# A change to a kernel

A Trainium2 kernel in Tile. Each change is traced through the code before it is run; then its result is given, and at the end why.

## The inputs

From the reference program:

~~~python
D_MODEL = 1024
BATCH = 1
SEQ = 2048
DEPTH = 1
CONV_CH = D_MODEL
CONV_K = 3
GMLP_CH = D_MODEL
GMLP_GROUPS = 8
GMLP_GROUP_CH = GMLP_CH // GMLP_GROUPS
CHUNK = 128
MEM_LEN = 256
XA_HEADS = 4
XA_HEAD_DIM = D_MODEL // XA_HEADS
XA_WIDTH = XA_HEADS * XA_HEAD_DIM
N_BRANCH = 3
W_IN_SIZES = (CONV_CH, CONV_CH, CONV_CH, GMLP_CH, GMLP_CH, XA_WIDTH, N_BRANCH * D_MODEL)
W_IN_COLS = sum(W_IN_SIZES)
W_IN_SPLITS = tuple(int(s) for s in np.cumsum(W_IN_SIZES)[:-1])
N_EXPERTS = 32
TOP_K = 4
D_FF = D_MODEL
SWIGLU_LIMIT = 7.0
SWIGLU_ALPHA = 1.702
LN_EPS = 1e-5
DEEPNORM_ALPHA = (2 * DEPTH) ** 0.25
DEEPNORM_BETA = (8 * DEPTH) ** -0.25
kernel_name = "hybrid_conv_gmlp_xattn_moe_deepnorm"
_first_inputs = setup_inputs
_narrow_inputs = setup_inputs
~~~

The reference program's inputs, by name, type and shape:

~~~text
x: float32 [1, 2048, 1024]
mem: float32 [1, 256, 1024]
w_in: float32 [1, 1024, 9216]
b_gate: float32 [1, 3072]
conv_w: float32 [1, 3, 1024]
gmlp_ws: float32 [1, 8, 128, 128]
gmlp_b: float32 [1, 8, 128]
gmlp_ln_g: float32 [1, 1024]
gmlp_ln_b: float32 [1, 1024]
mem_ln_g: float32 [1, 1024]
mem_ln_b: float32 [1, 1024]
w_kv: float32 [1, 1024, 2048]
w_conv_proj: float32 [1, 1024, 1024]
w_gmlp_proj: float32 [1, 1024, 1024]
w_xa_proj: float32 [1, 1024, 1024]
w_out: float32 [1, 1024, 1024]
ln1_g: float32 [1, 1024]
ln1_b: float32 [1, 1024]
w_router: float32 [1, 1024, 32]
b_router: float32 [1, 32]
w_gate_up: float32 [1, 32, 1024, 2048]
b_gate_up: float32 [1, 32, 2048]
w_down: float32 [1, 32, 1024, 1024]
b_down: float32 [1, 32, 1024]
ln2_g: float32 [1, 1024]
ln2_b: float32 [1, 1024]
~~~

## The kernel

This version passes the check below. Parts that the changes do not touch are left out, as marked.

~~~python
from contextlib import ExitStack
import concourse.bass as bass
import concourse.tile as tile
from concourse import mybir
from concourse.bass import ds
from concourse.masks import make_identity
from concourse._compat import with_exitstack
F32 = mybir.dt.float32
F32R = mybir.dt.float32r
BF16 = mybir.dt.bfloat16
I32 = mybir.dt.int32
U32 = mybir.dt.uint32
# ... lines 13 to 15 left out
PSUM = bass.MemoryType.PSUM
P = 128
D = 1024
KT = D // P
SEQ = 2048
TC = 512
NCHUNK = SEQ // TC
# ... lines 23 to 28 left out
UC = 256
NU = D // UC
# ... lines 31 to 33 left out
DUMMY = P
NROW = SEQ + DUMMY
LW = 32
LU = SEQ // P + 1
LSH = 12
NBLK = SEQ * TOPK // P + NE
CAPS = (552, 532, 476, 460, 416, 372, 344, 332, 324, 308, 304, 300, 288, 284, 272, 260,
        216, 212, 208, 196, 188, 188, 184, 176, 176, 160, 112, 104, 96, 80, 64, 52)
HALF = NE // 2
ORDER = tuple(r for i in range(HALF) for r in (NE - 1 - i, i))
COL_CB, COL_CC, COL_CH, COL_GU, COL_GV, COL_Q, COL_G = (i * D for i in range(7))
class Kern:
    def __init__(self, ctx, tc, a, out, dbg=None):
        self.ctx, self.tc, self.nc, self.a, self.out, self.dbg = ctx, tc, tc.nc, a, out, dbg or {}
        self.items = []
        self.bg = []
        self.scat = None
    def split(self, hi, lo, src):
# ... lines 52 to 58 stand in the diff
            self.nc.sync.dma_start(raw, src.rearrange("(k p) c -> p k c", p=P))
        return raw
    def half_unit(self):
        i, self.nhalf = self.nhalf, (self.nhalf + 1) % self.whalves
        wp, tag, bufs = (self.wp, "", 3) if i < 3 else (self.wp2, "2", self.whalves - 3)
        hi = wp.tile([P, KT // 2, UC], F32R, tag="whi" + tag, name="whi", bufs=bufs)
        lo = wp.tile([P, KT // 2, UC], F32R, tag="wlo" + tag, name="wlo", bufs=bufs)
        return hi, lo
    def split_half(self, raw, q):
        hi, lo = self.half_unit()
        self.split(hi, lo, raw[:, q * 4 : q * 4 + 4, :])
        return hi, lo
    def item(self, src, pe, epi=None, split=None):
        self.items.append((src, pe, epi, split or self.split_half))
    def run_items(self):
        items, self.items = self.items, []
        n = len(items)
        raws, parts = {}, {}
        wi = [i for i in range(n) if items[i][0] is not None]
        nl = ns = 0
        def load(upto):
            nonlocal nl
            while nl < min(upto, len(wi)):
                raws[wi[nl]] = self.load_unit(items[wi[nl]][0])
                nl += 1
# ... lines 84 to 102 stand in the diff
                self.bg.pop(0)()
            if items[i][2] is not None:
                items[i][2](ps)
    def mm_ch(self, parts, xh, xl, n, name="mm"):
        ps = self.pp.tile([P, 2, 512], F32, tag="mm", name=name)
        te = self.nc.tensor
        for q in range(2):
            hi, lo = parts[q]
            for ct in range(2):
                cs = slice(ct * P, ct * P + P)
                for k in range(4):
# ... lines 114 to 117 left out
                    te.matmul(o, hi[:, k, cs], xh[:, kk, :], start=first, stop=False)
                    te.matmul(o, hi[:, k, cs], xl[:, kk, :], start=False, stop=False)
                    te.matmul(o, lo[:, k, cs], xh[:, kk, :], start=False, stop=last)
        return ps
    def mm_tok(self, parts, xh, xl, name="mt"):
        ps = self.pp.tile([P, TT, UC], F32, tag="mm", name=name)
        te = self.nc.tensor
        for q in range(2):
            hi, lo = parts[q]
            for t in range(TT):
                tsl = slice(t * P, t * P + P)
# ... lines 129 to 137 left out
    def rstd(self, pool, v, n, name):
        ve = self.nc.vector
        hv = pool.tile([P, n], F32, tag=f"hv{n}", name="hv_" + name, bufs=2)
        ve.tensor_scalar(hv, v, EPS, None, ALU.add)
# ... lines 142 to 144 left out
        ve.tensor_scalar(y.bitcast(I32), s.bitcast(I32), -1.0, float(0x5F3759DF), ALU.mult, ALU.add)
        ve.tensor_scalar(hv, hv, -0.5, None, ALU.mult)
        for _ in range(3):
            ve.tensor_tensor(s, y, y, ALU.mult)
            ve.tensor_tensor(s, s, hv, ALU.mult)
            ve.scalar_tensor_tensor(y, s, 1.5, y, ALU.add, ALU.mult)
        return y
    def ln_stats(self, pool, x, mv, name):
        ve = self.nc.vector
# ... lines 154 to 157 left out
    def ln_affine(self, x, mean, rs, g, b):
        ve = self.nc.vector
        ve.scalar_tensor_tensor(x, x, mean, g, ALU.subtract, ALU.mult)
        ve.scalar_tensor_tensor(x, x, rs, b, ALU.mult, ALU.add)
# ... lines 162 to 165 left out
        self.bgate = cp.tile([P, 3 * KT], F32, name="bgate")
        self.convw = cp.tile([P, 3, KT], F32, name="convw")
        self.gam = cp.tile([P, KT], F32, name="gam")
        self.bet = cp.tile([P, KT], F32, name="bet")
        for j in range(3):
            nc.gpsimd.dma_start(self.convw[:, j, :], a["conv_w"][0, j].rearrange("(k p) -> p k", p=P), allow_slow_non_contiguous=True)
        nc.gpsimd.dma_start(self.bgate, a["b_gate"][0].rearrange("(k p) -> p k", p=P), allow_slow_non_contiguous=True)
        nc.gpsimd.dma_start(self.gam, a["gmlp_ln_g"][0].rearrange("(k p) -> p k", p=P), allow_slow_non_contiguous=True)
        nc.gpsimd.dma_start(self.bet, a["gmlp_ln_b"][0].rearrange("(k p) -> p k", p=P), allow_slow_non_contiguous=True)
# ... lines 175 to 181 stand in the diff
        self.ident = self.cp.tile([P, P], F32, name="ident")
# ... lines 183 to 188 stand in the diff
            self.pp = c2.enter_context(tc.tile_pool(name="pp", bufs=3, space=PSUM))
            self.pt = c2.enter_context(tc.tile_pool(name="pt", bufs=2, space=PSUM))
            self.wst = pa.tile([P, 2, KT, P], F32R, name="wst")
            self.b2 = pa.tile([P, KT, P], F32, name="b2")
            self.halo = pa.tile([P, KT, 2], F32, name="halo")
            self.bst = pa.tile([3 * NE, D], F32R, name="bst")
            self.gtt = pa.tile([3 * NE, TC], F32R, name="gtt")
            self.wr = pa.tile([P, KT, 2, NE], F32R, name="wr")
            self.brt = pa.tile([P, NE], F32, name="brt")
# ... lines 198 to 207 left out
            while self.bg:
                self.bg.pop(0)()
        with ExitStack() as c3:
            self.moe(c3)
# ... lines 212 to 217 left out
    def tr_psum(self, name):
        return self.pt.tile([P, 512], F32, tag="tr", name=name)
    def load_x(self, c):
        self.xm = self.pa.tile([P, TT, D], F32, tag="big", name="xm")
        for t in range(TT):
            row = c * TC + t * P
            self.nc.gpsimd.dma_start(self.xm[:, t, :], self.a["x"][0, row : row + P, :])
    def x_transpose(self, k):
        pt = self.tr_psum("xT")
        for t in range(TT):
            self.nc.tensor.transpose(pt[:, t * P : t * P + P], self.xm[:, t, k * P : k * P + P], self.ident)
        self.split(self.xh[:, k, :], self.xl[:, k, :], pt)
    def setup_tasks(self):
        nc, a, pa = self.nc, self.a, self.pa
        te, ve, se, gp = nc.tensor, nc.vector, nc.scalar, nc.gpsimd
        S = {}
        def load_mem():
            S["m"] = pa.tile([P, TT, D], F32, tag="Bh", name="mr")
            gp.dma_start(S["m"][:, 0:2, :], a["mem"][0].rearrange("(t p) d -> p t d", p=P))
# ... lines 237 to 244 left out
        def mem_tr():
            mt = pa.tile([P, 2, KT, MEM], F32R, tag="M", name="memT")
            self.mth, self.mtl = mt[:, 0], mt[:, 1]
            for k in range(0, KT, 2):
                pt = self.tr_psum("mT")
                for j in range(2):
                    for t in range(2):
                        te.transpose(pt[:, j * MEM + t * P : j * MEM + t * P + P], S["m"][:, t, (k + j) * P : (k + j) * P + P], self.ident)
                self.split(self.mth[:, k : k + 2, :], self.mtl[:, k : k + 2, :], pt.rearrange("p (j m) -> p j m", j=2))
# ... lines 254 to 256 left out
        def load_ws():
            S["w"] = pa.tile([P, KT, P], F32, tag="t4", name="wsr", bufs=2)
            gp.dma_start(S["w"], a["gmlp_ws"][0].rearrange("g t s -> t g s"))
            gp.affine_select(S["w"], S["w"], [[0, KT], [-1, P]], ALU.is_ge, 0.0, base=0, channel_multiplier=1)
            wrt = S["wr"] = pa.tile([P, KT, NE], F32, tag="u", name="wrt", bufs=1)
            gp.dma_start(wrt, a["w_router"][0].rearrange("(k p) e -> p k e", p=P))
            self.bcast_row(self.brt, a["b_router"][0])
        def ws_tr():
            self.split(self.wr[:, :, 0, :], self.wr[:, :, 1, :], S["wr"])
            S["f"] = pa.tile([P, KT, P], F32, tag="t4", name="wsf", bufs=2)
            for g in range(0, KT, 4):
                pt = self.tr_psum("wsT")
                for j in range(4):
                    te.transpose(pt[:, j * P : j * P + P], S["w"][:, g + j, :], self.ident)
                se.activation(S["f"][:, g : g + 4, :], pt.rearrange("p (g t) -> p g t", g=4), AF.Copy)
            self.split(self.wst[:, 0], self.wst[:, 1], S["f"])
            S["gb"] = pa.tile([P, KT, P], F32, tag="acc", name="gb")
            gp.dma_start(S["gb"], a["gmlp_b"][0].rearrange("g t -> (g t)").partition_broadcast(P))
        def ws_sum():
            ones = pa.tile([P, P], F32, tag="u", name="ones", bufs=1)
            ve.memset(ones, 1.0)
            for g in range(0, KT, 4):
                pr = self.tr_psum("rs")
                te.matmul(pr, ones, S["f"][:, g : g + 4, :].rearrange("p g t -> p (g t)"), start=True, stop=True)
                for j in range(4):
                    ve.scalar_tensor_tensor(self.b2[:, g + j, :], pr[:, j * P : j * P + P], self.bet[:, g + j : g + j + 1], S["gb"][:, g + j, :], ALU.mult, ALU.add)
        def load_bias():
            bd = S["bd"] = pa.tile([3 * NE, D], F32, tag="t4", name="bd", bufs=2)
            for i in range(3):
                gp.dma_start(bd[i * NE : i * NE + NE, :], a["b_down"][0])
        def bias():
            bd = S["bd"]
            se.activation(self.bst, bd, AF.Copy)
            mid = slice(NE, 2 * NE)
            bl = pa.tile([3 * NE, D], F32, tag="t4", name="bl", bufs=2)
# ... lines 292 to 294 left out
    def setup_items(self):
        nc, a, pa = self.nc, self.a, self.pa
        te, se = nc.tensor, nc.scalar
# ... lines 298 to 302 left out
        for which in range(2):
            for j in range(NU):
                c0 = which * D + j * UC
                self.item(a["w_kv"][0][:, c0 : c0 + UC], lambda w: self.mm_ch(w, self.mth, self.mtl, MEM), kv_epi(which, j))
        wq = {}
        def q_tr(h):
            def pe(raws):
                raw = raws[0]
                t = wq[h] = pa.tile([P, 2, 2, D], F32R, tag=("big", "M")[h % 2], name="wqT")
                for d in range(2):
                    for c4 in range(2):
                        pt = self.tr_psum("wqT")
                        for j in range(4):
                            te.transpose(pt[:, j * P : j * P + P], raw[:, c4 * 4 + j, d * P : d * P + P], self.ident)
                        cs = slice(c4 * 512, c4 * 512 + 512)
                        self.split(t[:, 0, d, cs], t[:, 1, d, cs], pt)
# ... lines 319 to 321 left out
        def q_mm(h):
            t = wq.pop(h)
            for c4 in range(2):
                stage = pa.tile([P, 4, HD], F32, tag="t4", name="mstage", bufs=2)
                for c2 in range(2):
                    ps = self.pp.tile([P, 2, 512], F32, tag="mm", name="mq")
                    for j in range(2):
                        c = c4 * 4 + c2 * 2 + j
                        o = ps[:, j, :HD]
                        cs = slice(c * P, c * P + P)
                        for d in range(2):
                            kk = 2 * h + d
                            te.matmul(o, t[:, 0, d, cs], self.kth[:, kk, :], start=d == 0, stop=False)
                            te.matmul(o, t[:, 0, d, cs], self.ktl[:, kk, :], start=False, stop=False)
                            te.matmul(o, t[:, 1, d, cs], self.kth[:, kk, :], start=False, stop=d == 1)
                    se.activation(stage[:, c2 * 2 : c2 * 2 + 2, :], ps[:, :, :HD], AF.Copy, scale=HD ** -0.5)
                nc.gpsimd.dma_start(self.md[c4 * 512 : c4 * 512 + 512, h * HD : h * HD + HD].rearrange("(k p) c -> p k c", p=P), stage)
        for h in range(HEADS):
            self.item(a["w_in"][0][:, COL_Q + h * HD : COL_Q + h * HD + HD], q_tr(h), None, split=lambda raw, q: raw)
        def v_pe(j):
            def pe(parts):
                for h2 in range(2):
                    stage = pa.tile([P, 4, UC], F32, tag="t4", name="vstage", bufs=2)
                    hi, lo = parts[h2]
                    for hh in range(2):
                        h = 2 * h2 + hh
                        ps = self.pp.tile([P, 2, 512], F32, tag="mm", name="mvv")
                        for mt in range(2):
                            o = ps[:, mt, :UC]
                            ms = slice(mt * P, mt * P + P)
# ... lines 352 to 357 left out
                        se.activation(stage[:, 2 * hh : 2 * hh + 2, :], ps[:, :, :UC], AF.Copy)
                    nc.gpsimd.dma_start(self.vd[h2 * 512 : h2 * 512 + 512, j * UC : j * UC + UC].rearrange("(k p) c -> p k c", p=P), stage)
# ... lines 360 to 362 left out
        for j in range(NU):
            self.item(a["w_xa_proj"][0][:, j * UC : j * UC + UC], v_pe(j))
    def routing_init(self):
        nc, tc, cp = self.nc, self.tc, self.cp
        gp, ve = nc.gpsimd, nc.vector
        self.lists = tc.dram_tile([NE * P * LW, 2], I32, name="lists")
        pa = self.pa
        lt = pa.tile([P, NE // 2, LU, 2], I32, tag="t4", name="lt", bufs=2)
        gp.memset(lt, 0.0)
        gp.iota(lt[:, :, :, 0], [[0, NE // 2], [0, LU]], base=SEQ, channel_multiplier=1)
        lv = self.lists.rearrange("(e p t) w -> p e (t w)", e=NE, p=P)
        for h in range(2):
            gp.dma_start(lv[:, h * NE // 2 : (h + 1) * NE // 2, : 2 * LU], lt.rearrange("p e t w -> p e (t w)"))
# ... lines 376 to 382 stand in the diff
        self.ones_b = cp.tile([P, P], BF16, name="ones_b")
        ve.memset(self.ones_b, 1.0)
        gp.affine_select(self.lower, self.ones_b, [[1, P]], ALU.is_gt, 0.0, base=0, channel_multiplier=-1)
        self.pad = cp.tile([P, 1], F32, name="pad")
        self.cum = cp.tile([P, NE], F32, name="cum")
        ve.memset(self.cum, 0.0)
    def router(self, t, th, tl):
        nc = self.nc
        te, ve = nc.tensor, nc.vector
# ... lines 392 to 401 left out
        ve.tensor_tensor(lg, ps[:, :NE], self.brt, ALU.add)
        ve.tensor_tensor(lg, ps[:, NE : 2 * NE], lg, ALU.add)
# ... lines 404 to 406 left out
        ve = self.nc.vector
# ... lines 408 to 411 left out
    def route_tasks(self, c, ts):
        nc, sm = self.nc, self.sm
        te, ve, se, gp = nc.tensor, nc.vector, nc.scalar, nc.gpsimd
        n, t0 = len(ts), ts[0]
        sl = slice(t0, t0 + n)
        S = {}
        def choose():
            gt = S["gt"] = sm.tile([P, n, TOPK], F32, tag="gt", name="gt")
            ve.tensor_tensor(gt, self.v8[:, sl, :TOPK], self.v8[:, sl, 0:1].to_broadcast([P, n, TOPK]), ALU.subtract)
            se.activation(gt, gt, AF.Exp)
# ... lines 422 to 431 left out
            ve.tensor_reduce(sel, eq.rearrange("p t k e -> p t e k"), AX.X, ALU.add)
            ve.tensor_copy(selb, sel.rearrange("p t e -> p (t e)"))
            for t in range(n):
                ve.tensor_copy(cumb[:, t * NE : t * NE + NE], self.cum)
                ve.tensor_tensor(self.cum, self.cum, sel[:, t, :], ALU.add)
        def place():
            eq, gt = S["eq"], S["gt"]
            ps = self.tr_psum("pos")
# ... lines 440 to 447 left out
            ve.tensor_reduce(pf, pq, AX.X, ALU.add)
# ... lines 449 to 455 left out
            ve.tensor_reduce(sg, gt, AX.X, ALU.add)
# ... lines 457 to 459 left out
            gp.iota(ent[:, :, :, 0], [[P, n], [0, TOPK]], base=c * TC + t0 * P, channel_multiplier=1)
            for t in range(n):
                for k in range(TOPK):
                    gp.memset(self.pad, 0.0)
                    i = gp.indirect_dma_start(
                        out=self.lists[:], out_offset=bass.IndirectOffsetOnAxis(ap=dst[:, t, k : k + 1], axis=0),
                        in_=ent[:, t, k, :], in_offset=None)
                    if self.scat is not None:
# ... lines 468 to 475 left out
            ve.tensor_reduce(g, pq.rearrange("p t k e -> p t e k"), AX.X, ALU.add)
            se.activation(gs[:, :, 0, :].bitcast(F32R), g, AF.Copy)
            ve.tensor_copy(gs[:, :, 1, :], gs[:, :, 0, :])
            ve.tensor_tensor(gs[:, :, 2, :], g, gs[:, :, 0, :], ALU.subtract)
        def spread():
            gs = S["gs"]
            pt = self.tr_psum("gT")
            for t in range(n):
                te.transpose(pt[: 3 * NE, t * P : t * P + P], gs[:, t].rearrange("p h e -> p (h e)"), self.ident)
            se.activation(self.gtt[:, t0 * P : (t0 + n) * P], pt[: 3 * NE, : n * P], AF.Copy)
        return [choose, place, spread]
    def yacc_init(self, c, t, r):
        nc = self.nc
        for q in range(2):
            ps = self.tr_psum("gb")
            nc.tensor.matmul(ps, self.gtt[:, t * P : t * P + P], self.bst[:, q * 512 : q * 512 + 512], start=True, stop=True)
# ... lines 492 to 498 stand in the diff
        cp = self.cp
        cb = sm.tile([P, NE], BF16, tag="cb", name="cb")
        ve.tensor_copy(cb, self.cum)
        ps = self.tr_psum("cnt")
        te.matmul(ps[:, :NE], self.ones_b, cb, start=True, stop=True)
        cnt = cp.tile([P, NE], F32, name="cnt")
        ve.tensor_copy(cnt, ps[:, :NE])
        key = cp.tile([P, NE], F32, name="key")
        ve.tensor_scalar(key, cnt, float(NE), None, ALU.mult)
# ... lines 508 to 511 left out
        ve.tensor_reduce(col[:, 0:1], tmp, AX.X, ALU.add)
        ve.tensor_tensor(tmp, cnt[:NE, :], self.ident[:NE, :NE], ALU.mult)
        ve.tensor_reduce(col[:, 1:2], tmp, AX.X, ALU.add)
        ve.tensor_scalar(tmp, key[:NE, :], col[:, 0:1], None, ALU.is_gt)
        ve.tensor_reduce(col[:, 2:3], tmp, AX.X, ALU.add)
        onehot = cp.tile([NE, NE], F32, name="onehot")
        ve.tensor_scalar(onehot, self.iota_e[:NE, :], col[:, 2:3], None, ALU.is_equal)
        lhs = cp.tile([NE, NE], F32, name="rlhs")
        ve.memset(lhs, 0.0)
        gp.iota(lhs[:, 0:1], [[0, 1]], base=0, channel_multiplier=1, allow_small_or_imprecise_dtypes=True)
        self.iota_c = lhs[:, 0:1]
        pe = self.tr_psum("eid")
        te.matmul(pe[:NE, :NE], lhs, onehot, start=True, stop=True)
        self.eid = cp.tile([1, NE], I32, name="eid")
# ... lines 526 to 540 stand in the diff
            if i == 0:
                e.fetch()
                for t in range(e.T):
# ... lines 544 to 560 stand in the diff
        caps = cp.tile([NE, NE], F32, name="caps")
        for r in range(NE):
            gp.memset(caps[:, r : r + 1], float(CAPS[r]))
        v = cp.tile([NE, 8], F32, name="ov")
        vi = cp.tile([NE, 2], I32, name="ovi")
        vb = cp.tile([NE, 2], BF16, name="ovb")
        cap, over, base, top, off = (v[:, i : i + 1] for i in range(5))
        ve.tensor_tensor(caps, caps, self.onehot, ALU.mult)
        ve.tensor_reduce(cap, caps, AX.X, ALU.add)
        ve.tensor_tensor(over, self.rcol[:, 1:2], cap, ALU.subtract)
        ve.tensor_scalar(over, over, 0.0, float(P - 1), ALU.max, ALU.add)
# ... lines 572 to 579 left out
        ve.tensor_tensor(top, base, over, ALU.add)
        ve.tensor_scalar(off, base, float(-P), None, ALU.mult)
        ve.tensor_tensor(off, off, cap, ALU.add)
        blk = cp.tile([NE, NBLK], F32, name="blk")
        gp.iota(blk, [[1, NBLK]], base=0, channel_multiplier=0, allow_small_or_imprecise_dtypes=True)
# ... lines 585 to 588 left out
        ve.tensor_scalar(mk[:, 1, :], blk, float(P), off, ALU.mult, ALU.add)
# ... lines 590 to 593 left out
        pt = self.tr_psum("ovt")
        te.matmul(pt[:, : 3 * NBLK], ones, mk.rearrange("e a b -> e (a b)"), start=True, stop=True)
        self.tabs = cp.tile([P, NBLK], F32, name="tabs")
        self.tabe = cp.tile([P, NBLK], I32, name="tabe")
        ve.tensor_copy(self.tabs, pt[:, NBLK : 2 * NBLK])
        ve.tensor_copy(self.tabe, pt[:, 2 * NBLK : 3 * NBLK])
        tot = cp.tile([1, 2], F32, name="tot")
        toti = cp.tile([1, 1], I32, name="toti")
        ve.tensor_reduce(tot[:, 0:1], pt[0:1, :NBLK], AX.X, ALU.add)
        ve.tensor_copy(toti, tot[:, 0:1])
        self.iota_p = cp.tile([P, 1], F32, name="iota_p")
# ... lines 605 to 632 stand in the diff
                e.gate_epi(ps, j)
            elif kind == "u":
                e.up_epi(ps, j)
            else:
                e.down_epi(ps, j)
        self.item((e, kind, j), pe, epi)
    def final(self, c4):
        nc, a = self.nc, self.a
        ve, se, gp = nc.vector, nc.scalar, nc.gpsimd
        pf = c4.enter_context(self.tc.tile_pool(name="pf", bufs=1))
        g = pf.tile([P, D], F32, name="ln2g")
        b = pf.tile([P, D], F32, name="ln2b")
        self.bcast_row(g, a["ln2_g"][0])
        self.bcast_row(b, a["ln2_b"][0])
# ... lines 647 to 653 stand in the diff
            rs = self.rstd(pf, mv[:, :, 1], G, "2")
            nm = pf.tile([P, G], F32, tag="nm", name="nm", bufs=2)
            ve.scalar_tensor_tensor(nm, mv[:, :, 0], -1.0, rs, ALU.mult, ALU.mult)
            for t in range(G):
                se.activation(y[:, t, :], y[:, t, :], AF.Identity, bias=nm[:, t : t + 1], scale=rs[:, t : t + 1])
                ve.tensor_tensor(y[:, t, :], y[:, t, :], g, ALU.mult)
                gp.tensor_tensor(y[:, t, :], y[:, t, :], b, ALU.add)
                row = (t0 + t) * P
                nc.scalar.dma_start(self.out[0, row : row + P, :], y[:, t, :])
class Chunk:
    def __init__(self, k, c):
        self.k, self.c = k, c
    def wcol(self, base, j):
        return self.k.a["w_in"][0][:, base + j * UC : base + j * UC + UC]
# ... lines 668 to 671 left out
    def emit(self, nxt):
        k, c = self.k, self.c
        a = k.a
        last = nxt is None
        if c == 0:
            early, late = k.setup_tasks()
            k.bg += early
# ... lines 679 to 681 left out
        for j in range(1, NU):
            for w in ("cc", "ch", "cb"):
                self.conv_item(w, j)
        if c == 0:
            k.item(None, lambda w: k.bg.extend(late))
            k.setup_items()
        for j in range(NU):
            k.item(self.wcol(COL_GV, j), self.zt, self.gv_epi(j))
        self.projections(0, a["w_conv_proj"][0], "y", range(NU))
        for j in range(NU):
# ... lines 692 to 694 left out
        self.projections(1, a["w_gmlp_proj"][0], "gm", range(NU))
        self.projections(2, k.vd, "pr", range(NU - 2))
        self.gate_item(2, NU - 2)
        self.gate_item(2, NU - 1)
        if not last:
            self.proj_item(2, k.vd, "pr", NU - 2, lambda: nxt.transposes(range(0, KT // 2)))
            self.proj_item(2, k.vd, "pr", NU - 1, lambda: nxt.transposes(range(KT // 2, KT)))
            nxt.conv_item("cc", 0)
            nxt.conv_item("ch", 0)
            for j in range(NU):
                k.item(a["w_out"][0][:, j * UC : j * UC + UC], lambda w: k.mm_tok(w, *self.mg), self.out_epi(j))
        else:
            self.wo = [None] * NU
            self.proj_item(2, k.vd, "pr", NU - 2)
            self.wo_item(0)
            self.wo_item(1)
            self.proj_item(2, k.vd, "pr", NU - 1)
# ... lines 712 to 723 left out
    def ch_epi(self, j):
        k, pa, ve, se = self.k, self.k.pa, self.k.nc.vector, self.k.nc.scalar
        def epi(ps):
            self.acc = pa.tile([P, 2, TC], F32, tag="acc", name="acc")
            for ct in range(2):
# ... lines 729 to 734 left out
                se.activation(acc, u[:, 2:], AF.Copy, scale=k.convw[:, 2, kk : kk + 1])
                ve.scalar_tensor_tensor(acc, u[:, 1 : TC + 1], k.convw[:, 1, kk : kk + 1], acc, ALU.mult, ALU.add)
                ve.scalar_tensor_tensor(acc, u[:, 0:TC], k.convw[:, 0, kk : kk + 1], acc, ALU.mult, ALU.add)
        return epi
    def cb_epi(self, j):
        k, ve = self.k, self.k.nc.vector
# ... lines 741 to 749 left out
    def gv_epi(self, j):
        k = self.k
        def epi(ps):
            if j == 0:
                self.gv = k.pa.tile([P, TT, D], F32, tag="big", name="gv")
            k.nc.scalar.activation(self.gv[:, :, j * UC : j * UC + UC], ps, AF.Gelu_apprx_tanh)
            if j == NU - 1:
                k.bg += [lambda t=t: self.gv_ln(t) for t in range(TT)]
        return epi
    def gv_ln(self, t):
        k, ve = self.k, self.k.nc.vector
# ... lines 761 to 768 left out
    def gate_item(self, b, j):
        self.k.item(self.wcol(COL_G + b * D, j), self.zx, self.gate_epi(b, j))
    def proj_item(self, b, w, src, j, extra=None):
# ... lines 772 to 777 left out
        k.item(w[:, j * UC : j * UC + UC], pe, self.proj_epi(b, j))
# ... lines 779 to 795 left out
    def proj_epi(self, b, j):
        k, ve = self.k, self.k.nc.vector
        def epi(ps):
# ... lines 799 to 803 left out
            for ct in range(2):
# ... lines 805 to 809 left out
                else:
                    ve.tensor_tensor(g, ps[:, ct, :], g, ALU.mult)
                    ve.tensor_tensor(m, m, g, ALU.add)
                if b == 2:
                    k.split(self.mg[0][:, kk, :], self.mg[1][:, kk, :], m)
            if b == 2 and j == NU - 1:
                self.r = k.pa.tile([P, TT, D], F32, tag="M", name="r")
                k.nc.gpsimd.dma_start(self.r, k.a["x"][0, self.c * TC : self.c * TC + TC].rearrange("(t p) d -> p t d", p=P))
                self.lw = k.pa.tile([P, 2, D], F32, tag="big", name="lw")
# ... lines 819 to 821 left out
    def gu_pe(self, j):
        k, te = self.k, self.k.nc.tensor
        def pe(w):
            ps = self.zx(w)
            fs = []
            for ct in range(2):
                g = 2 * j + ct
                f = k.tr_psum("f")
                gs = slice((g % 4) * P, (g % 4) * P + P)
# ... lines 831 to 836 left out
                fs.append(f)
            return ps, fs
        return pe
    def gu_epi(self, j):
        k, ve, se = self.k, self.k.nc.vector, self.k.nc.scalar
        def epi(r):
# ... lines 843 to 846 left out
            se.activation(gs, ps, AF.Gelu_apprx_tanh)
            for ct in range(2):
                kk = 2 * j + ct
                t = k.pa.tile([P, TT, P], F32, tag="u", name="ft", bufs=1)
                ve.scalar_tensor_tensor(
                    t, fs[ct].rearrange("p (n t) -> p n t", n=TT), k.gam[:, kk : kk + 1],
                    k.b2[:, kk : kk + 1, :].to_broadcast([P, TT, P]), ALU.mult, ALU.add)
# ... lines 854 to 857 left out
    def sc_epi(self, h):
        k, ve, se = self.k, self.k.nc.vector, self.k.nc.scalar
        def epi(ps):
            if h == 0:
                self.p = k.pa.tile([P, TT, D], F32, tag="big", name="probs")
# ... lines 863 to 865 left out
            for t in range(TT):
                se.activation(self.p[:, t, h * HD : h * HD + HD], ps[:, t, :], AF.Exp, bias=nm[:, t : t + 1], accum_out=sm[:, t : t + 1])
# ... lines 868 to 871 left out
            k.bg.append(lambda: self.p_tr(h))
        return epi
    def p_tr(self, h):
# ... lines 875 to 877 left out
        for mt in range(2):
            kk = 2 * h + mt
            pt = k.tr_psum("pT")
            for t in range(TT):
                k.nc.tensor.transpose(pt[:, t * P : t * P + P], self.p[:, t, kk * P : kk * P + P], k.ident)
            k.split(self.pr[0][:, kk, :], self.pr[1][:, kk, :], pt)
# ... lines 884 to 889 left out
    def out_epi(self, j):
        k, ve = self.k, self.k.nc.vector
        def epi(ps):
            r = self.r[:, :, j * UC : j * UC + UC]
            ve.scalar_tensor_tensor(r, r, ALPHA, ps, ALU.mult, ALU.add)
            if j == NU - 1:
# ... lines 896 to 900 left out
                for t in range(TT + 1):
                    k.bg.append(lambda t=t: norm(t))
                    if t < TT:
                        k.bg.append(lambda t=t: self.x1_tr(t))
                k.bg += k.route_tasks(self.c, range(TT))
                for h in range(2):
                    k.bg.append(lambda h=h: [k.yacc_init(self.c, t, self.r) for t in (2 * h, 2 * h + 1)])
        return epi
    def wo_item(self, j):
        k = self.k
        def split(raw, q):
# ... lines 912 to 918 left out
            else:
                self.x1s = k.slot("B")
                hi, lo = (p[:, : KT // 2, UC:] for p in self.x1s)
            k.split(hi, lo, raw[:, q * 4 : q * 4 + 4, :])
            self.wo[j] = self.wo[j] or []
            self.wo[j].append((hi, lo))
            return hi, lo
        k.item(k.a["w_out"][0][:, j * UC : j * UC + UC], lambda w: None, None, split=split)
    def last_pe(self, t):
        k, te = self.k, self.k.nc.tensor
        def pe(_):
            ps = k.pp.tile([P, NU, UC], F32, tag="mm", name="lo")
            xh, xl = self.mg
            tsl = slice(t * P, t * P + P)
            for q in range(2):
                for j in range(NU):
# ... lines 935 to 950 left out
    def last_epi(self, t):
        k, ve = self.k, self.k.nc.vector
        def epi(ps):
            r = self.r[:, t, :]
            ve.scalar_tensor_tensor(r, r, ALPHA, ps.rearrange("p j c -> p (j c)"), ALU.mult, ALU.add)
# ... lines 956 to 971 left out
    def ln1(self, t):
# ... lines 973 to 978 left out
        row = self.c * TC + t * P
        k.nc.gpsimd.dma_start(k.x1d[row : row + P, :], x)
    def x1_tr(self, t):
# ... lines 982 to 984 left out
            if not last:
                self.x1s = k.slot("B")
            self.x1t = {}
        x = self.r[:, t, :]
        i = t % 2 if last else t
        h, l = self.x1t[t] = tuple(p[:, :, i * P : i * P + P] for p in self.x1s)
        for kk in range(0, KT, 4):
            pt = k.tr_psum("x1T")
            for j in range(4):
# ... lines 994 to 1000 stand in the diff
        self.T = -(-C // P)
        self.m = C - (self.T - 1) * P
        self.half = self.m <= P // 2
        self.F = (self.T - 1) * P if self.half else C
        self.mw = self.m if self.T == 1 else max(self.m, 97)
        self.FW = self.F if self.half else (self.T - 1) * P + self.mw
        self.two = C < 256
# ... lines 1008 to 1013 stand in the diff
        self.biases()
        self.lst = k.sm.tile([P, SEQ // P, 2], I32, tag="lst", name="lst", bufs=3)
        src = k.lists.rearrange("(e p t) w -> e p (t w)", e=NE, p=P)[ds(self.reg, 1), :, : 2 * (LU - 1)]
        nc.sync.dma_start(self.lst.rearrange("p t w -> p (t w)"), src.rearrange("a p x -> (a p) x"))
    def biases(self):
# ... lines 1019 to 1025 stand in the diff
        k, nc = self.k, self.k.nc
        ve = nc.vector
        self.reg = nc.sync.value_load(k.tabe[0:1, ds(i, 1)], min_val=0, max_val=NE - 1)
        self.biases()
        dst = k.sm.tile([P, 1], I32, tag="odst", name="odst")
        pi = k.sm.tile([P, 1], I32, tag="opi", name="opi")
        ph = k.sm.tile([P, 1], I32, tag="oph", name="oph")
        st = k.sm.tile([P, 1], F32, tag="ost", name="ost")
        ve.tensor_copy(st, k.tabs[:, ds(i, 1)])
        ve.tensor_copy(dst, k.tabe[:, ds(i, 1)])
        ve.tensor_tensor(st, st, k.iota_p, ALU.add)
# ... lines 1037 to 1039 left out
        self.lst = k.sm.tile([P, 1, 2], I32, tag="olst", name="olst")
        nc.gpsimd.indirect_dma_start(
            out=self.lst[:, 0, :], out_offset=None, in_=k.lists[:],
            in_offset=bass.IndirectOffsetOnAxis(ap=dst[:], axis=0))
    def src(self, kind, j):
        a = self.k.a
        if kind == "d":
            w = a["w_down"][0][ds(self.reg, 1), :, j * UC : j * UC + UC]
        else:
            c0 = (kind == "u") * D + j * UC
            w = a["w_gate_up"][0][ds(self.reg, 1), :, c0 : c0 + UC]
# ... lines 1051 to 1053 left out
    def gather(self, t):
        k, nc = self.k, self.k.nc
        m = self.rows(t)
        xg = self.xg[t] = k.px.tile([P, D], F32, tag="xg", name="xg", bufs=2)
        nc.gpsimd.indirect_dma_start(
            out=xg[:m, :], out_offset=None, in_=k.x1d[:],
            in_offset=bass.IndirectOffsetOnAxis(ap=self.lst[:m, t, 0:1], axis=0))
    def prep(self, t):
        k, nc = self.k, self.k.nc
        m = self.rows(t)
        xg = self.xg.pop(t)
        for h in range(0, KT, 4):
            pt = k.tr_psum("xsT").rearrange("p (j t) -> p j t", j=4)
            for j in range(4):
                nc.tensor.transpose(pt[:, j, :m], xg[:m, (h + j) * P : (h + j) * P + P], k.ident[:m, :m])
            cs = slice(t * P, t * P + m)
            k.split(self.xs[:, h : h + 4, 0, cs], self.xs[:, h : h + 4, 1, cs], pt[:, :, :m])
    def up(self, parts, kind, j):
        k, te = self.k, self.k.nc.tensor
        C, xs = self.C, self.xs
        pss = [k.pp.tile([P, 2, 512], F32, tag="mm", name="up") for _ in self.sub]
        for q in range(2):
            hi, lo = parts[q]
            for (s0, s1), ps in zip(self.sub, pss):
                for ct in range(2):
                    cs = slice(ct * P, ct * P + P)
                    for kk in range(4):
                        kg = q * 4 + kk
                        first, last = kg == 0, kg == KT - 1
                        if self.two:
                            o = ps[:, ct, : 2 * C]
                            xv = xs[:, kg, :, :].rearrange("p h c -> p (h c)")
                            te.matmul(o, hi[:, kk, cs], xv, start=first, stop=False)
                            te.matmul(ps[:, ct, :C], lo[:, kk, cs], xs[:, kg, 0, :], start=False, stop=last)
                        else:
                            o = ps[:, ct, : s1 - s0]
                            te.matmul(o, hi[:, kk, cs], xs[:, kg, 0, s0:s1], start=first, stop=False)
                            te.matmul(o, hi[:, kk, cs], xs[:, kg, 1, s0:s1], start=False, stop=False)
                            te.matmul(o, lo[:, kk, cs], xs[:, kg, 0, s0:s1], start=False, stop=last)
        return pss
    def biased(self, t, ps, ct, b, hi_lim, lo_lim, n):
        ve, se = self.k.nc.vector, self.k.nc.scalar
        C = self.C
        if self.two:
            se.activation(t, ps[:, ct, C : 2 * C], AF.Identity, bias=b)
            ve.tensor_tensor(t, ps[:, ct, :C], t, ALU.add)
            if lo_lim is None:
# ... lines 1101 to 1103 left out
        else:
            ve.tensor_scalar(t, ps[:, ct, :n], b, hi_lim, ALU.add, ALU.min)
    def gate_epi(self, pss, j):
        k, se = self.k, self.k.nc.scalar
        X2 = k.px.tile([P, 2, self.C], F32, tag="X", name="X")
        self.X = []
        for (s0, s1), ps in zip(self.sub, pss):
            n = s1 - s0
            X = X2[:, :, s0:s1]
            for ct in range(2):
                b = self.bgu[:, 2 * j + ct : 2 * j + ct + 1]
                self.biased(X[:, ct, :n], ps, ct, b, LIMIT, None, n)
            se.activation(X[:, :, :n], X[:, :, :n], AF.Gelu_apprx_sigmoid)
            self.X.append(X)
    def up_epi(self, pss, j):
        k, ve = self.k, self.k.nc.vector
        if j == 0:
            n = KT * 2 * self.FW
            flat = k.px.tile([P, n + self.half * KT * P], F32R, tag="act" + self.cls, name="act")
# ... lines 1123 to 1129 left out
        for (s0, s1), ps, X in zip(self.sub, pss, self.X):
            n = s1 - s0
            for ct in range(2):
                kk = 2 * j + ct
                b = self.bgu[:, KT + kk : KT + kk + 1]
                t = k.px.tile([P, 512], F32, tag="ut", name="ut", bufs=2)
# ... lines 1136 to 1147 left out
    def down(self, parts, j):
        k, te = self.k, self.k.nc.tensor
        T = self.T
        pss = [k.pp.tile([P, 4, UC], F32, tag="mm", name="dn") for _ in range(-(-T // 4))]
        for q in range(2):
            hi, lo = parts[q]
            for t in range(T):
                ps = pss[t // 4]
                half = self.half and t == T - 1
                m = self.mw if t == T - 1 else P
                for kk in range(4):
                    kg = q * 4 + kk
                    first = kg == 0 and t % 2 == 0
                    last = kg == KT - 1 and (t % 2 == 1 or t == T - 1)
# ... lines 1162 to 1165 left out
                        te.matmul(o, av, lo[:, kk, :], start=False, stop=last)
                    else:
                        o = ps[:m, t % 4, :]
                        ah, al = (self.act[:, kg, h, t * P : t * P + m] for h in range(2))
                        te.matmul(o, ah, hi[:, kk, :], start=first, stop=False)
                        te.matmul(o, ah, lo[:, kk, :], start=False, stop=False)
                        te.matmul(o, al, hi[:, kk, :], start=False, stop=last)
        return pss
    def down_epi(self, pss, j):
# ... lines 1175 to 1183 stand in the diff
            g = self.lst[:m, t, 1:2].bitcast(F32)
            y = self.yr[:m, t, cs]
            if self.half and t == T - 1:
                lo = k.px.tile([P // 2, UC], F32, tag="ut", name="dlo", bufs=2)
                ve.tensor_copy(lo[:m, :], ps[P // 2 : P // 2 + m, t % 4, :])
                ve.tensor_tensor(lo[:m, :], ps[:m, t % 4, :], lo[:m, :], ALU.add)
# ... lines 1190 to 1200 stand in the diff
    k = Kern(ctx, tc, a, out, dbg)
    with tc.manual_schedule():
        k.phase_a()
_INS = [
    "x", "mem", "w_in", "b_gate", "conv_w", "gmlp_ws", "gmlp_b", "gmlp_ln_g", "gmlp_ln_b", "mem_ln_g", "mem_ln_b",
    "w_kv", "w_conv_proj", "w_gmlp_proj", "w_xa_proj", "w_out", "ln1_g", "ln1_b", "w_router", "b_router",
    "w_gate_up", "b_gate_up", "w_down", "b_down", "ln2_g", "ln2_b",
]
def kernel(**inputs):
# ... lines 1210 to 1214 left out
    for name in _INS:
        arr = _np.ascontiguousarray(inputs[name])
        arrays[f"in_{name}"] = arr
        args[name] = nc.dram_tensor(f"in_{name}", arr.shape, mybir.dt.from_np(arr.dtype), kind="ExternalInput").ap()
    out = nc.dram_tensor("out", (1, SEQ, D), F32, kind="ExternalOutput").ap()
# ... lines 1220 to 1223 left out
~~~

## The check

Each version is built for the chip and then run in the instruction-level simulator with its race detector on. The run must end, and the outputs must be finite and agree with the reference within bounds. A version can fail by a data race, a semaphore race, a deadlock, NaN or inf, wrong values, a read of memory that it has not written, or a refusal by the build. The simulator fills memory that was never written with NaN and refuses most reads of bytes that still belong to an earlier tile. Tile gives a tile its slot at its first write; tiles of one tag take their slots in the order in which the code first writes them, while other ready work may be reordered; a deadlock over slots is found when the kernel is built. The race detector takes semaphore waits and drains, with what follows from them, as order. Queue order serves between TensorE's matmuls and transposes, except in the row-tile case below; on another engine it does not order a compute instruction's write after an earlier compute instruction's read, whatever the distance. It also counts as data races, when nothing orders them, two engines on one PSUM bank and 32-partition quadrant, reads included; two matmuls from different row tiles of one tiling mode into one bank and quadrant; and two Pool instructions in which different Q7 cores both read or both write the same 16 partitions, the cores being counted from each operand's start partition. A wait on an engine's compute instruction covers its earlier compute instructions. Most reads of SBUF or PSUM bytes last written under another tensor's name are refused, padding included.

## Change 1, to the kernel above

~~~diff
--- before.py
+++ after.py
@@ -52,7 +52,9 @@
         self.nc.scalar.activation(hi, src, AF.Copy)
         self.nc.vector.tensor_tensor(lo, src, hi.bitcast(F32), ALU.subtract)
     def load_unit(self, src):
-        raw = self.wp.tile([P, KT, UC], F32, tag="raw", name="raw", bufs=2)
+        i, self.nraw = self.nraw, (self.nraw + 1) % self.wraws
+        wp, tag, bufs = (self.wp, "", 2) if i < 2 else (self.wp2, "2", self.wraws - 2)
+        raw = wp.tile([P, KT, UC], F32, tag="raw" + tag, name="raw", bufs=bufs)
         if isinstance(src, tuple):
             self.nc.sync.dma_start(raw, src[0].src(*src[1:]))
         else:
@@ -84,19 +86,20 @@
         def split(upto):
             nonlocal ns
             while ns < min(upto, 2 * len(wi)):
+                load(ns // 2 + self.wraws)
                 i = wi[ns // 2]
                 parts.setdefault(i, []).append(items[i][3](raws[i], ns % 2))
                 if ns % 2:
                     raws.pop(i)
                 ns += 1
-        load(2)
+        load(self.wraws)
         split(2)
         done = 0
         for i in range(n):
             if items[i][0] is not None:
                 done += 1
                 split(2 * done + self.whalves - 3)
-                load(ns // 2 + 2)
+                load(ns // 2 + self.wraws)
                 split(2 * done + max(2, self.whalves - 2))
             ps = items[i][1](parts.pop(i, None))
             if self.bg:
@@ -175,7 +178,7 @@
     def phase_a(self):
         nc, tc, a = self.nc, self.tc, self.a
         self.x1d = tc.dram_tile([NROW, D], F32, name="x1d")
-        self.yacc = tc.dram_tile([NROW, D], F32, name="yacc")
+        self.yacc = [tc.dram_tile([NROW, D // 2], F32, name=f"yacc{h}") for h in range(2)]
         self.md = tc.dram_tile([D, D], F32, name="md")
         self.vd = tc.dram_tile([D, D], F32, name="vd")
         self.cp = self.ctx.enter_context(tc.tile_pool(name="const", bufs=1))
@@ -183,6 +186,7 @@
         make_identity(nc, self.ident)
         self.wp = self.ctx.enter_context(tc.tile_pool(name="wp", bufs=1))
         self.whalves, self.nhalf = 3, 0
+        self.wraws, self.nraw = 2, 0
         with ExitStack() as c2:
             self.pa = pa = c2.enter_context(tc.tile_pool(name="pa", bufs=1))
             self.sm = c2.enter_context(tc.tile_pool(name="sm", bufs=1))
@@ -376,7 +380,8 @@
         z = pa.tile([P, D], F32, tag="acc", name="z")
         gp.memset(z, 0.0)
         gp.dma_start(self.x1d[SEQ:NROW, :], z)
-        gp.dma_start(self.yacc[SEQ:NROW, :], z)
+        for h in range(2):
+            gp.dma_start(self.yacc[h][SEQ:NROW, :], z[:, : D // 2])
         self.iota_e = cp.tile([P, NE], F32, name="iota_e")
         gp.iota(self.iota_e, [[1, NE]], base=0, channel_multiplier=0, allow_small_or_imprecise_dtypes=True)
         self.lower = cp.tile([P, P], BF16, name="lower")
@@ -492,7 +497,8 @@
             x = r[:, t, q * 512 : q * 512 + 512]
             nc.vector.scalar_tensor_tensor(x, x, ALPHA, ps, ALU.mult, ALU.add)
         row = c * TC + t * P
-        nc.gpsimd.dma_start(self.yacc[row : row + P, :], r[:, t, :])
+        for h in range(2):
+            nc.gpsimd.dma_start(self.yacc[h][row : row + P, :], r[:, t, h * 512 : h * 512 + 512])
     def rank(self):
         nc, sm = self.nc, self.sm
         te, ve, se, gp = nc.tensor, nc.vector, nc.scalar, nc.gpsimd
@@ -526,15 +532,18 @@
         ve.tensor_copy(self.eid, pe[0:1, :NE])
         self.rcol, self.onehot = col, onehot
     def moe(self, c3):
-        nc, tc, a = self.nc, self.tc, self.a
-        te, ve, se, gp = nc.tensor, nc.vector, nc.scalar, nc.gpsimd
+        tc = self.tc
         self.sm = c3.enter_context(tc.tile_pool(name="sm2", bufs=1))
+        self.pp = c3.enter_context(tc.tile_pool(name="pp2", bufs=3, space=PSUM))
+        self.pt = c3.enter_context(tc.tile_pool(name="pt2", bufs=2, space=PSUM))
         self.px = c3.enter_context(tc.tile_pool(name="px", bufs=1))
         self.wp2 = c3.enter_context(tc.tile_pool(name="wp2", bufs=1))
-        self.whalves, self.nhalf = 5, 0
-        self.pp = c3.enter_context(tc.tile_pool(name="pp2", bufs=3, space=PSUM))
-        self.pt = c3.enter_context(tc.tile_pool(name="pt2", bufs=2, space=PSUM))
-        exps = [Expert(self, i, r) for i, r in enumerate(ORDER)]
+        self.whalves, self.nhalf = 6, 0
+        self.wraws, self.nraw = 3, 0
+        self.experts()
+        self.overflow()
+    def experts(self):
+        exps = [Expert(self, r) for r in ORDER]
         for i, e in enumerate(exps):
             prev = exps[i - 1] if i else None
             nxt = exps[i + 1] if i + 1 < len(exps) else None
@@ -544,17 +553,15 @@
                     e.gather(t)
                 for t in range(e.T):
                     e.prep(t)
-            for j in range(NU):
-                self.eitem(e, "g", j, nxt)
-                self.eitem(e, "u", j, nxt)
-                if prev is not None:
-                    self.eitem(prev, "d", j, nxt)
+            steps = [(x, kind, j) for j in range(NU) for x, kind in ((e, "g"), (e, "u"), (prev, "d")) if x is not None]
+            todo = nxt.schedule(len(steps)) if nxt is not None else {}
+            for n, (x, kind, j) in enumerate(steps):
+                self.eitem(x, kind, j, todo.get(n, ()))
         for j in range(NU):
-            self.eitem(exps[-1], "d", j, None)
+            self.eitem(exps[-1], "d", j)
         self.run_items()
         while self.bg:
             self.bg.pop(0)()
-        self.overflow()
     def overflow(self):
         nc, tc, cp = self.nc, self.tc, self.sm
         te, ve, se, gp = nc.tensor, nc.vector, nc.scalar, nc.gpsimd
@@ -605,28 +612,25 @@
         gp.iota(self.iota_p, [[0, 1]], base=0, channel_multiplier=1, allow_small_or_imprecise_dtypes=True)
         n = nc.values_load(toti[0:1, 0:1], min_val=0, max_val=NBLK)
         with tc.For_i(0, n, 1) as i:
-            e = Expert(self, 1, None)
+            e = Expert(self, None)
             e.xs = self.px.tile([P, KT, 2, P], F32R, tag="xsb", name="xs")
             e.xg = {}
             e.fetch_block(i)
             e.gather(0)
             e.prep(0)
             for j in range(NU):
-                self.eitem(e, "g", j, None)
-                self.eitem(e, "u", j, None)
+                self.eitem(e, "g", j)
+                self.eitem(e, "u", j)
             for j in range(NU):
-                self.eitem(e, "d", j, None)
+                self.eitem(e, "d", j)
             self.run_items()
-    def eitem(self, e, kind, j, nxt):
+    def eitem(self, e, kind, j, todo=()):
         def pe(w):
-            if kind == "g" and nxt is not None:
-                if j == 0:
-                    nxt.fetch()
+            for after, f in todo:
+                if after:
+                    self.bg.append(f)
                 else:
-                    n = -(-nxt.T // 3)
-                    for t in range((j - 1) * n, min(j * n, nxt.T)):
-                        nxt.gather(t)
-                        self.bg.append(lambda t=t: nxt.prep(t))
+                    f()
             return e.down(w, j) if kind == "d" else e.up(w, kind, j)
         def epi(ps):
             if kind == "g":
@@ -647,7 +651,8 @@
         G = 2
         for t0 in range(0, SEQ // P, G):
             y = pf.tile([P, G, D], F32, tag="y", name="y", bufs=4)
-            nc.sync.dma_start(y, self.yacc[t0 * P : (t0 + G) * P, :].rearrange("(t p) d -> p t d", p=P))
+            for h in range(2):
+                nc.sync.dma_start(y[:, :, h * 512 : h * 512 + 512], self.yacc[h][t0 * P : (t0 + G) * P, :].rearrange("(t p) d -> p t d", p=P))
             mv = pf.tile([P, G, 2], F32, tag="mv", name="mv", bufs=2)
             for t in range(G):
                 self.ln_stats(pf, y[:, t, :], mv[:, t, :], "2")
@@ -994,7 +999,7 @@
                 k.nc.tensor.transpose(pt[:, j * P : j * P + P], x[:, (kk + j) * P : (kk + j) * P + P], k.ident)
             k.split(h[:, kk : kk + 4, :], l[:, kk : kk + 4, :], pt.rearrange("p (j t) -> p j t", j=4))
 class Expert:
-    def __init__(self, k, pos, r):
+    def __init__(self, k, r):
         self.k, self.r = k, r
         self.cls = "a" if r is not None and r < HALF else "b"
         C = self.C = P if r is None else CAPS[r]
@@ -1008,6 +1013,15 @@
         n = 1 if C <= 512 else 2
         h = -(-C // n // 4) * 4
         self.sub = [(i * h, min(C, i * h + h)) for i in range(n)]
+    def schedule(self, n):
+        todo = {i: [] for i in range(n)}
+        todo[0].append((False, self.fetch))
+        for t in range(self.T):
+            g = min(1 + 2 * t, n - 4 + t // 2)
+            p = min(4 + 2 * t, n - 1)
+            todo[g].append((False, lambda t=t: self.gather(t)))
+            todo[p].append((True, lambda t=t: self.prep(t)))
+        return todo
     def fetch(self):
         k, nc, a = self.k, self.k.nc, self.k.a
         self.reg = nc.sync.value_load(k.eid[0:1, self.r : self.r + 1], min_val=0, max_val=NE - 1)
@@ -1019,7 +1033,7 @@
         k, nc, a = self.k, self.k.nc, self.k.a
         self.bgu = k.sm.tile([P, 2 * KT], F32, tag="bgu", name="bgu", bufs=3)
         nc.sync.dma_start(self.bgu, a["b_gate_up"][0][ds(self.reg, 1), :].rearrange("a (k p) -> p (a k)", p=P), allow_slow_non_contiguous=True)
-        nc.vector.tensor_scalar(self.bgu[:, KT:], self.bgu[:, KT:], 1.0, None, ALU.add)
+        nc.gpsimd.tensor_scalar(self.bgu[:, KT:], self.bgu[:, KT:], 1.0, None, ALU.add)
         self.xs = k.px.tile([P, KT, 2, self.C], F32R, tag="xs" + self.cls, name="xs")
         self.xg = {}
     def fetch_block(self, i):
@@ -1175,9 +1189,9 @@
         k, nc = self.k, self.k.nc
         ve, se, gp = nc.vector, nc.scalar, nc.gpsimd
         T = self.T
-        if j == 0:
-            self.yr = k.px.tile([P, T, D], F32, tag="yr" + self.cls, name="yr")
-        cs = slice(j * UC, j * UC + UC)
+        if j % 2 == 0:
+            self.yr = k.px.tile([P, T, D // 2], F32, tag="yr" + self.cls, name="yr")
+        cs = slice(j % 2 * UC, j % 2 * UC + UC)
         for t in range(T):
             ps = pss[t // 4]
             m = self.rows(t)
@@ -1190,11 +1204,11 @@
                 se.activation(y, lo[:m, :], AF.Copy, scale=g)
             else:
                 se.activation(y, ps[:m, t % 4, :], AF.Copy, scale=g)
-        if j == NU - 1:
+        if j % 2:
             for t in range(T):
                 m = self.rows(t)
                 gp.indirect_dma_start(
-                    out=k.yacc[:], out_offset=bass.IndirectOffsetOnAxis(ap=self.lst[:m, t, 0:1], axis=0),
+                    out=k.yacc[j // 2][:], out_offset=bass.IndirectOffsetOnAxis(ap=self.lst[:m, t, 0:1], axis=0),
                     in_=self.yr[:m, t, :], in_offset=None, compute_op=ALU.add)
 @with_exitstack
 def tile_kernel(ctx: ExitStack, tc: tile.TileContext, a, out, dbg=None):
~~~

### Trace

1. The diff, hunk by hunk.
 - `load_unit`: raw tiles rotate over `wraws` slots, two under tag "raw" in `wp`, the rest under "raw2" in `wp2`.
 - `run_items`: `load(ns // 2 + self.wraws)` runs inside `split`; the initial load is `wraws`.
 - `phase_a`: `yacc` becomes two DRAM tiles [NROW, 512]; `wraws, nraw = 2, 0`.
 - `routing_init`, `yacc_init`, `final`: each yacc access is done per half.
 - `moe`: PSUM pools are opened earlier, `whalves` is 6, `wraws` is 3; `experts` is split out.
 - `experts` and `eitem`: fetch, gather and prep of the next expert come from `schedule(n)`.
 - `biases`: the +1 moves from Vector to Pool.
 - `down_epi`: `yr` is [P, T, 512], scattered after j=1 and j=3.

2. Phase A with `wraws` 2. At item i, `split(2*done + 0)` finds ns already 2i+2. The outer load reaches item i+2. Then the split of item i+1 calls `load(i+1+2)`, which is the same bound. The first call splits 0 and 1 with `load(2)`. The sequence is the earlier one, with slots 0 and 1 alternating, so `bufs = wraws - 2 = 0` is never used.

3. MoE with `wraws` 3 and `whalves` 6. At item 0, `split(5)` starts at ns=2 and loads item 3 into raw slot 0; raw 0 was consumed at ns=1. At a middle item i, ns=2i+4 loads up to item i+4, whose slot held raw i+1, split at ns=2i+3. The halves then reach 2i+5; its slot was half 2i-1, read by item i-1. Does a load need `reg` before fetch? The next expert's first item lies 8 or 12 items after the fetch at step 0, and lookahead is 4. `self.reg = nc.sync.value_load(...)` closes this.

4. Space. `wp2` grows by two 4 KiB half tiles and an 8 KiB raw, 16384 B. `yr` shrinks by 10240 B (T=5) and 4096 B (T=2). Net growth is 2048 B. The printed tiles: `wp` 40960; `wp2` 32768; xs 35328+13824; xg 8192; X 4416; act 36864+14400; ut 4096; yr 10240+4096. These give 205184 B. The const tiles add about 2368 and `sm2` about 3872, so about 211424 of about 212,800 (about 208 KiB). The Trainium skill gives about 208 KiB usable on its SBUF page. Unprinted tiles may alter this, so space is tight but no printed line exceeds it. PSUM is 3×4 KiB plus 2×2 KiB, exactly 16 KiB, as before.

5. Accumulating scatters. `yr` columns for j=0,1 are 0..255 and 256..511, then `yacc[0]`; j=2,3 go to `yacc[1]`. The j=2 write needs the slot of the first `yr`, whose readers, the j=1 scatters, are already emitted. Index rows come from `lst`, and the dummies are SEQ+p, distinct per partition. Two scatters to one row must be ordered by completion, as the DMA page of the Trainium skill demands; each half is one tracked DRAM tile, so Tile supplies those waits.

6. `nc.gpsimd.tensor_scalar(self.bgu[:, KT:], ...)` reads and writes SBUF fp32 with an immediate, starting at partition 0. No PSUM is involved, and each Q7 core keeps its own partitions. Its input comes by a sync DMA under the same tile, and its readers are the biased adds that Tile orders after it.

7. `schedule`, ordinary case: n=12, T=5. Gathers fall at steps 1, 3, 5, 7, 9 and preps at 4, 6, 8, 10, 11. For t=4: g=min(9, 10)=9 and p=min(12, 11)=11. With two xg slots, gather 2 at step 5 follows prep 0 at step 4, and gather 4 at 9 follows prep 2 at 8. One background task is popped per item, so all five are emitted by step 11. This case holds.

8. `schedule`, first expert. `ORDER` begins 31, 0, 30. For expert 31, `prev` is None, so `steps` has only g and u: n=8. `nxt` is rank 0 with C=552 and T=5. Gathers:
 - t=0: g=min(1,4)=1; t=1: g=min(3,4)=3; t=2: g=min(5,5)=5; t=3: g=min(7,5)=5; t=4: g=min(9,6)=6.
 Preps:
 - t=0: 4; t=1: 6; t=2: min(8,7)=7; t=3: 7; t=4: 7.

9. Slots first. Gather 3 is emitted at step 5, but xg 1, whose slot it needs, is read by prep 1 at step 6. Is that a deadlock? Pool stands at gather 3, while prep 1 needs only gather 1, which is earlier on Pool. Gather 4 (step 6) waits for prep 2 (step 7), which needs gather 2, also earlier. Expert 31 has no scatters yet, so nothing that PE needs is stuck behind gather 3 before those preps. No cycle follows.

10. Now the drain of `self.bg`. The code runs `if self.bg:` then `self.bg.pop(0)()`, once per item. Step 4 pops prep 0, step 6 pops prep 1. At step 7 three preps are appended (`self.bg.append(f)`), and only prep 2 is popped. Prep 3 and prep 4 remain, and the printed code has no flush before the next expert; `while self.bg` runs only after all items.

11. Item 8 is expert rank 0's ("g", 0). Its `pe` calls `e.up(w, "g", 0)` first; prep 3 is popped only after that, and prep 4 after item 9. For C=552, `sub` is (0, 276) and (276, 552). The second block reads `xs[:, kg, 0, 276:552]`. Preps 0 to 2 wrote columns 0..383 only. Columns 384..551 of this first "xsa" tile have no write emitted ahead of the read. A dependency tracker cannot order a read after a write that comes later in the program; it would only hold prep 3 until the read ends.

12. What the read meets: `xs` already has its slot through prep 0, so there is no slot wait. The bytes are either untouched, or left from a phase A tile in the same SBUF, which is refused as another tensor's. The old code queued 2, 2 and 1 preps at g items 2, 4 and 6, and emptied them by item 6, so this is new.

13. Other experts: with n=12 and T at most 5, step 7 applies, and smaller T finishes sooner. Only the first transition fails, but it runs on every execution.

14. Weighing: the read in step 11 is fixed by program order and holds on every schedule. It comes early in the MoE phase, before any output exists. Space is close but fits on printed tiles. The forecast is a refused read of unwritten or foreign bytes in `xs`.

Verdict before the run: it reads memory that it has not written, or goes out of bounds (chance of passing: 4 in 100).

### Result

The version read memory that it had not written, or went out of bounds.

~~~text
RuntimeError: Attempt to read data for sbuf tensor xs_20208 (id: 1698) accessed memory that's potentially conflicting with
  - lw_19249 (line 823, id: 1617)
~~~

## Trying a fix

Steps 8 to 12 found this fault. `xs_20208` is most likely rank 0's `xs`, and `lw_19249`, from line 823, the phase A tile whose bytes lie under its unwritten columns. A repair must give every prep its own step, as `bg` pops only one per item.

~~~diff
--- before.py
+++ after.py
@@ -1019,5 +1019,5 @@
         for t in range(self.T):
             g = min(1 + 2 * t, n - 4 + t // 2)
-            p = min(4 + 2 * t, n - 1)
+            p = min(4 + 2 * t, n - self.T + t)
             todo[g].append((False, lambda t=t: self.gather(t)))
             todo[p].append((True, lambda t=t: self.prep(t)))
~~~

For n=8 and T=5 the preps fall at steps 3, 4, 5, 6, 7, one pop each, so all columns are written before item 8. Gathers stay at 1, 3, 5, 5, 6, none after its prep, and each reused xg slot is released by an earlier prep. With n=12 the steps are unchanged. No tile grows. What remains is a fault that the early stop hid, in the scatters, the overflow loop or the Pool addition; none is evident. Chance of passing: 88 in 100.

The patched version passed the check.

The run confirms that distinct prep steps remove the refused read; it was not run on a chip. The patch cures the fault. It gives up room between gather and prep: tile 2 has both at step 5, where prep 2 was at step 7. "must give every prep its own step" is false: emptying `bg` before item 8, for example in `run_items`, would serve. The `biases` hunk was not tested alone.

## Why change 1 failed

The deciding rule, from the check, is that most reads of bytes that still belong to an earlier tile are refused, the matmul's read here among them. Tile tracks dependencies in program order, so a later prep could only wait behind the read. Before the change, at most two preps were queued at a g item, and the u item after it popped the second. By the code's order a chip would multiply stale bytes into the first gate and up results (j = 0) of the expert of rank 0 (not run).

The trace in hindsight. Steps 8, 10 and 11 decided it, and their numbers recount. Step 12 left open whether the bytes were untouched or foreign; the message settles it. Step 4 could only estimate const and `sm2`, since some of their tiles are declared in left-out lines. That the simulator ran, and that the patched version leaves these sizes alone and passes, settles the fit. Step 9 is borne out by the failing version, which was built without a deadlock over slots; the patched version does not test that order, since it emits prep 1 at step 4, before gather 3.

To carry over. When work is queued on a list drained one entry per item, compare entries queued with items left before the consumer, especially for the shortest schedule: here the first expert, with 8 steps against 12.
